# Adaptively modulated layer: gated convolution, causal attention, feed-forward, two layer norms

A Trainium2 kernel in Tile, and a series of changes to it. Each change is traced through the code, then its result is given.

The kernel runs one layer over 256 tokens: an input projection, a gated 31-tap convolution branch, an eight-head causal attention branch, a gated merge, a layer norm, a feed-forward block and a second layer norm. `chunk` loads weights, ScalarE and VectorE split them into a high and a low part, and `group` traces three TensorE matmuls per product into PSUM banks of tag "a" (six buffers) or "m" (two buffers). The generator `ada` builds thirteen modulation pieces beside this work; `chunk` advances it by `rates["ada"]`, and each finished piece queues a call in `later` that runs three ticks on, or sooner when `ada_until` forces it. SBUF tags such as `h14`, `acc` and `raw` are reused, and a tile gets its slot at its first write, in code order within the tag. Tracked reads and writes order the engines, with a few issue-order edges added by `order` and `issue_after`.

## The inputs

The reference program's inputs, by name, type and shape:

~~~text
x: float32 [1, 256, 2048]
c: float32 [1, 2048]
w_ada: float32 [1, 2048, 12288]
b_ada: float32 [1, 12288]
w_in: float32 [1, 2048, 9216]
conv_dw_w: float32 [1, 31, 1024]
conv_dw_b: float32 [1, 1024]
conv_ln_g: float32 [1, 1024]
conv_ln_b: float32 [1, 1024]
w_conv_out: float32 [1, 1024, 2048]
b_conv_out: float32 [1, 2048]
w_attn_out: float32 [1, 1024, 2048]
w_out: float32 [1, 2048, 2048]
ln1_g: float32 [1, 2048]
ln1_b: float32 [1, 2048]
w_up: float32 [1, 2048, 11264]
ffn_dw_w: float32 [1, 3, 5632]
ffn_dw_b: float32 [1, 5632]
w_down: float32 [1, 5632, 2048]
ln2_g: float32 [1, 2048]
ln2_b: float32 [1, 2048]
~~~

## The kernel

This version passes the check below.

~~~python
from collections import deque
from contextlib import ExitStack
import concourse.bass as bass
import concourse.tile as tile
from concourse import mybir
from concourse._compat import with_exitstack
F32 = mybir.dt.float32
F32R = mybir.dt.float32r
AF = mybir.ActivationFunctionType
OP = mybir.AluOpType
AX = mybir.AxisListType
PSUM = bass.MemoryType.PSUM
D = 2048
S = 256
KT = D // 128
CC = 1024
CT = CC // 128
CK = 31
H = 8
HD = 128
ROT = 32
FF = 5632
FT = FF // 128
EPS = 1e-5
ALPHA = 2.0 ** 0.25
QSCALE = HD ** -0.5
NEG = -1e30
@with_exitstack
def layer_kernel(ctx: ExitStack, tc: tile.TileContext, x, c, w_ada, b_ada, w_in, conv_dw_w, conv_dw_b,
                 conv_ln_g, conv_ln_b, w_conv_out, b_conv_out, w_attn_out, w_out, ln1_g, ln1_b,
                 w_up, ffn_dw_w, ffn_dw_b, w_down, ln2_g, ln2_b, k_ident, k_mask, k_rope, out):
    nc = tc.nc
    x = x[0]
    w_ada, b_ada, w_in, w_conv_out, w_attn_out, w_out, w_up, w_down = (
        t[0] for t in (w_ada, b_ada, w_in, w_conv_out, w_attn_out, w_out, w_up, w_down))
    conv_dw_w, ffn_dw_w = conv_dw_w[0], ffn_dw_w[0]
    ln2_g, ln2_b = ln2_g[0], ln2_b[0]
    cst = ctx.enter_context(tc.tile_pool(name="cst", bufs=1))
    big = ctx.enter_context(tc.tile_pool(name="big", bufs=1))
    st = ctx.enter_context(tc.tile_pool(name="st", bufs=5))
    wk = ctx.enter_context(tc.tile_pool(name="wk", bufs=2))
    ps = ctx.enter_context(tc.tile_pool(name="ps", bufs=2, space=PSUM))
    def pst(name, tag="m"):
        return ps.tile([128, 512], F32, tag=tag, name=name, bufs=6 if tag == "a" else 2)
    def slot(i, shape, dt, name):
        return big.tile(shape, dt, tag=f"h{i}", name=name)
    def traced():
        return nc.cur_bb.bb.instructions
    def order(a, b):
        tc.add_manual_dep(b, a.name, mybir.DependencyInfo(mybir.DependencyClass.NoSync, mybir.DependencyReason.DATA),
                          reason="issue order")
    lazy = set()
    def idle(op):
        lazy.add(op.ins.name)
    def keep_order(start, engines=(mybir.EngineType.DVE, mybir.EngineType.Activation)):
        last = {}
        for ins in list(traced())[start:]:
            if ins.engine in engines:
                if ins.engine in last:
                    order(last[ins.engine], ins)
                last[ins.engine] = ins
        return last
    def wide(i, dt, name):
        return [slot(i + j, [128, 8, 256], dt, f"{name}{j}") for j in range(2)]
    ident = cst.tile([128, 128], F32, name="ident")
    rows = slot(13, [128, 6, 128], F32, "rows")
    nc.scalar.dma_start(rows[0:16, 0], c.rearrange("o (r p) -> (o r) p", p=128))
    nc.scalar.dma_start(ident, k_ident)
    nc.scalar.dma_start(rows[0:96, 1], b_ada.rearrange("(r p) -> r p", p=128))
    xr = [slot(i, [128, D], F32, f"xr{i}") for i in (11, 16)]
    def load_x(a, b):
        prev = [i for i in traced() if i.engine == mybir.EngineType.SP][-1]
        for t in range(2):
            op = nc.sync.dma_start(xr[t][:, a * 128:b * 128], x[t * 128:(t + 1) * 128, a * 128:b * 128])
            order(prev, op.ins)
    def columns(name, i, n):
        p = pst(name + "_ps")
        nc.tensor.transpose(p[:, :n], rows[:n, i], ident[:n, :n])
        t = cst.tile([128, n], F32, name=name)
        return t, p[:, :n]
    def vec(ap):
        return ap.rearrange("o (r p) -> (o r) p", p=128)
    ccol, p = columns("ccol", 0, 16)
    nc.scalar.activation(ccol, p, AF.Silu)
    bada, p = columns("bada", 1, 96)
    nc.scalar.copy(bada, p)
    ones = cst.tile([128, 128], F32, name="ones")
    nc.gpsimd.memset(ones, 1.0)
    mask = cst.tile([128, 256], F32, name="mask")
    ropec = cst.tile([128, 256], F32, name="ropec")
    ropes = cst.tile([128, 256], F32, name="ropes")
    rows2 = wk.tile([44, 128], F32, name="rows2", bufs=1)
    def load_vectors():
        prev = [i for i in traced() if i.engine == mybir.EngineType.SP][-1]
        def put(dst, src):
            nc.gpsimd.dma_start(dst, src)
        r0 = 0
        for ap, n in ((conv_dw_b, 8), (conv_ln_g, 8), (conv_ln_b, 8), (b_conv_out, 16), (ln1_g, 16), (ln1_b, 16),
                      (ffn_dw_b, 44)):
            put(rows[r0:r0 + n, 2], vec(ap))
            r0 += n
        cwr = conv_dw_w.rearrange("k (r p) -> (k r) p", p=128)
        fwr = ffn_dw_w.rearrange("k (r p) -> (k r) p", p=128)
        put(rows[:, 3], cwr[:128])
        put(rows[:120, 4], cwr[128:])
        put(rows[:88, 5], fwr[:88])
        put(rows2, fwr[88:])
        put(mask, k_mask)
        put(ropec, k_rope[0])
        put(ropes, k_rope[1])
    xT = wide(0, F32, "xT")
    def turn_x(a, b, late=False):
        for k in range(a, b, 2):
            p = pst("px", "m")
            for j in range(2):
                for t in range(2):
                    op = nc.tensor.transpose(p[:, j * 256 + t * 128:j * 256 + t * 128 + 128],
                                             xr[t][:, (k + j) * 128:(k + j + 1) * 128], ident)
                    if late:
                        idle(op)
            nc.scalar.copy(xT[k // 8][:, k % 8:k % 8 + 2], p.rearrange("p (a b) -> p a b", a=2))
    def cwcol(k, t):
        i = k * CT + t
        return cw[i // 128][:, i % 128:i % 128 + 1]
    def fwcol(k, t):
        i = k * FT + t
        return fw[i // 88][:, i % 88:i % 88 + 1]
    mod = cst.tile([128, 96], F32, name="mod")
    ada_done = [0]
    pieces, spare, EA = [0], [0], 1
    LZ = 99
    later = []
    quiet = [False]
    cap = [9]
    def ada(cols, done, n=None):
        n = n or 1024 // len(cols)
        piece = pieces[0]
        pieces[0] += 1
        w = n * len(cols)
        m = 1024 // w
        acc_all = wk.tile([128, 1024], F32, tag="acc", name="acc", bufs=2)
        acc = acc_all[:, :w]
        row = cols[0] >= 5 * D
        if row:
            nc.gpsimd.memset(acc, 0.0)
            nc.gpsimd.dma_start(acc[0:1], b_ada[cols[0]:cols[0] + n].rearrange("(o n) -> o n", o=1))
        for k0 in range(0, KT, m):
            if piece < EA:
                raw = slot((8, 9, 10, 12, 14, 15)[spare[0] % 6], [128, 1024], F32, "araw")
                spare[0] += 1
            else:
                raw = st.tile([128, 1024], F32, tag="raw", name="araw")
            for j in range(m):
                src = w_ada[(k0 + j) * 128:(k0 + j + 1) * 128]
                if len(cols) == 2:
                    src = src[:, cols[0]:cols[0] + 4096].rearrange("p (a b) -> p a b", a=2)[:, :, :n]
                    nc.sync.dma_start(raw[:, j * w:(j + 1) * w].rearrange("p (a b) -> p a b", a=2), src)
                else:
                    nc.sync.dma_start(raw[:, j * w:(j + 1) * w], src[:, cols[0]:cols[0] + n])
            for j in range(m):
                k = k0 + j
                r = raw[:, j * w:(j + 1) * w]
                if not cols[0]:
                    h = acc_all[:, (k % 2) * 512:(k % 2) * 512 + 512]
                    if k < 2:
                        nc.vector.tensor_scalar(h, r, ccol[:, k:k + 1], None, OP.mult)
                    else:
                        nc.vector.scalar_tensor_tensor(h, r, ccol[:, k:k + 1], h, OP.mult, OP.add)
                    if k == KT - 1:
                        nc.vector.tensor_tensor(acc, acc, h, OP.add)
                elif k == 0 and not row:
                    nc.scalar.activation(acc, r, AF.Copy, scale=ccol[:, 0:1])
                else:
                    op = nc.vector.scalar_tensor_tensor(acc, r, ccol[:, k:k + 1], acc, OP.mult, OP.add)
                    if ada_done[0] >= LZ:
                        idle(op)
            yield 1.15 if k0 else 0.1
        later.append([3, lambda: done(acc, cols, n)])
        ada_done[0] += 1
        yield 0.3
    def to_columns(acc, cols, n, quick=False):
        w = n * len(cols)
        red = wk.tile([128, 8], F32, tag="red", name="red")
        junk = wk.tile([128, 128], F32, tag="junk", name="junk", bufs=1)
        for b in range(w // 512):
            p = pst("pa")
            for i in range(4):
                j = b * 4 + i
                nc.tensor.transpose(p[:, i * 128:(i + 1) * 128], acc[:, j * 128:(j + 1) * 128], ident)
            if quick:
                nc.vector.tensor_reduce(red[:, b * 4:b * 4 + 4], p.rearrange("p (a b) -> p a b", a=4), AX.X, OP.add)
            else:
                for i in range(4):
                    j = b * 4 + i
                    nc.scalar.activation(junk, p[:, i * 128:(i + 1) * 128], AF.Copy, accum_out=red[:, j:j + 1])
        m = n // 128
        for i, c0 in enumerate(cols):
            a = c0 // 128
            if (a // 16) % 3 == 0:
                nc.vector.tensor_tensor(mod[:, a:a + m], red[:, i * m:(i + 1) * m], bada[:, a:a + m], OP.add)
            else:
                nc.vector.scalar_tensor_tensor(mod[:, a:a + m], red[:, i * m:(i + 1) * m], 1.0, bada[:, a:a + m],
                                               OP.add, OP.add)
    uh, ul = wide(2, F32R, "uh"), wide(4, F32R, "ul")
    def split(hi, lo, src, tmp=None):
        nc.scalar.copy(hi, src)
        nc.vector.tensor_tensor(lo, src, hi.bitcast(F32), OP.subtract)
    def make_u(acc, cols, n):
        start = len(traced())
        to_columns(acc, cols, n, True)
        if not cols[0]:
            ready.append(chunk(in_src(0)[:128], 1024, True))
        for k in range(cols[0] // 128, cols[0] // 128 + n // 128):
            h, j = divmod(k, 8)
            t = wk.tile([128, 256], F32, tag="t", bufs=4, name="u")
            sc, sh = mod[:, 16 + k:17 + k], mod[:, k:k + 1]
            nc.scalar.activation(t, xT[h][:, j], AF.Identity, bias=sh, scale=sc)
            split(uh[h][:, j], ul[h][:, j], t)
        if not cols[0]:
            for ins in keep_order(start).values():
                head.enter_context(tc.issue_after(ins))
    ready, head = [], ExitStack()
    gate2 = []
    ada_q = deque()
    bg_q = deque()
    att_q = deque()
    for i in range(2):
        ada_q.append(ada([i * 256, D + i * 256], make_u, 256))
    for i in range(1, 4):
        ada_q.append(ada([i * 512, D + i * 512], make_u))
    g1 = cst.tile([128, 16], F32, name="g1")
    def make_g1(acc, cols, n):
        to_columns(acc, cols, n)
        a = cols[0] // 128
        nc.vector.tensor_scalar(g1[:, a - 32:a - 24], mod[:, a:a + 8], 1.0 / ALPHA, None, OP.mult)
    for i in range(2):
        ada_q.append(ada([2 * D + i * 1024], make_g1))
    u2h, u2l, after_ln1 = [], [], []
    def make_u2(acc, cols, n):
        to_columns(acc, cols, n)
        k0 = (cols[0] - 3 * D) // 128
        u2_cols(k0)
        after_ln1.append(k0)
        if normed[0] > k0:
            u2_tiles(k0, min(4, normed[0] - k0))
    x1 = []
    def x1_tokens():
        x1.extend(slot((8, 10)[t], [128, D], F32, f"x1_{t}") for t in range(2))
        for k in range(0, KT, 2):
            for j in range(2):
                h, i = divmod(k + j, 8)
                idle(nc.scalar.activation(xT[h][:, i], xT[h][:, i], AF.Identity, bias=l1b[:, k + j:k + j + 1],
                                     scale=l1g[:, k + j:k + j + 1]))
            yield 0.3
        yield 1.0
        for k in range(0, KT, 2):
            p = pst("px1")
            for t in range(2):
                for j in range(2):
                    nc.tensor.transpose(p[:, t * 256 + j * 128:t * 256 + j * 128 + 128],
                                        xT[(k + j) // 8][:, (k + j) % 8, t * 128:(t + 1) * 128], ident)
            for t in range(2):
                nc.scalar.copy(x1[t][:, k * 128:k * 128 + 256], p[:, t * 256:t * 256 + 256])
            yield 0.5
    normed = [0]
    us = cst.tile([128, 16], F32, name="us")
    ub = cst.tile([128, 16], F32, name="ub")
    def u2_cols(k0):
        ks = slice(k0, k0 + 4)
        t2, s2 = mod[:, 48 + k0:52 + k0], mod[:, 64 + k0:68 + k0]
        nc.vector.tensor_tensor(us[:, ks], l1g[:, ks], s2, OP.mult)
        nc.vector.tensor_tensor(ub[:, ks], l1b[:, ks], s2, OP.mult)
        nc.vector.tensor_tensor(ub[:, ks], ub[:, ks], t2, OP.add)
    def u2_tiles(k0, n=4):
        for k in range(k0, k0 + n):
            h, j = divmod(k, 8)
            t = wk.tile([128, 256], F32, tag="t", bufs=4, name="u2")
            if k < 2:
                nc.scalar.activation(u2h[h][:, j], xT[h][:, j], AF.Identity, bias=ub[:, k:k + 1], scale=us[:, k:k + 1])
                nc.scalar.activation(t, xT[h][:, j], AF.Identity, bias=ub[:, k:k + 1], scale=us[:, k:k + 1])
                nc.vector.tensor_tensor(u2l[h][:, j], t, u2h[h][:, j].bitcast(F32), OP.subtract)
                continue
            nc.scalar.activation(t, xT[h][:, j], AF.Identity, bias=ub[:, k:k + 1], scale=us[:, k:k + 1])
            split(u2h[h][:, j], u2l[h][:, j], t)
        if k0 + n == KT:
            bg_q.append(x1_tokens())
    for i in range(4):
        ada_q.append(ada([3 * D + i * 512, 4 * D + i * 512], make_u2))
    for i in range(2):
        ada_q.append(ada([5 * D + i * 1024], lambda acc, cols, n: gate2.append(acc)))
    def drain(q):
        while q:
            for _ in q[0]:
                pass
            q.popleft()
    def ada_until(n):
        while ada_done[0] < n:
            if next(ada_q[0], None) is None:
                ada_q.popleft()
        finish(ada_done[0] - n)
    def finish(keep=0):
        while len(later) > keep:
            later.pop(0)[1]()
    def tick():
        for e in later:
            e[0] -= 1
        while later and later[0][0] <= 0:
            later.pop(0)[1]()
    class Rate:
        def __init__(self):
            self.left = 0.0
        def step(self, q, amount):
            self.left += amount
            while q and self.left > 0:
                r = next(q[0], None)
                if r is None:
                    q.popleft()
                else:
                    self.left -= r
            if not q:
                self.left = 0.0
    rates = {"ada": 0.0, "bg": 0.0, "att": 0.7}
    r_ada, r_bg, r_att = Rate(), Rate(), Rate()
    def chunk(src, width, two=False):
        n = src.shape[0] // 128
        raw = st.tile([128, 1024], F32, tag="raw", name="wraw")[:, :n * width]
        if n > 1:
            nc.sync.dma_start(raw.rearrange("p (j c) -> p j c", j=n), src.rearrange("(j p) c -> p j c", j=n))
        elif two:
            nc.sync.dma_start(raw.rearrange("p (a b) -> p a b", a=2), src)
        else:
            nc.sync.dma_start(raw, src)
        if not quiet[0]:
            tick()
        wh = st.tile([128, 1024], F32R, tag="wh", name="wh", bufs=3)[:, :n * width]
        wl = st.tile([128, 1024], F32R, tag="wl", name="wl", bufs=3)[:, :n * width]
        nc.scalar.copy(wh, raw)
        nc.vector.tensor_tensor(wl, raw, wh.bitcast(F32), OP.subtract)
        if ada_done[0] < cap[0] and not quiet[0]:
            r_ada.step(ada_q, rates["ada"])
        r_att.step(att_q, rates["att"])
        r_bg.step(bg_q, rates["bg"])
        return wh, wl
    def feat(banks, part, wh, wl, ah, al, first, last):
        for i in range(len(banks) * part, len(banks) * (part + 1)):
            o = banks[i // 2][:, (i % 2) * 256:(i % 2) * 256 + 256]
            cs = slice(i * 128, (i + 1) * 128)
            nc.tensor.matmul(o, wh[:, cs], ah, start=first and i % 2 == 0, stop=False, skip_group_check=True)
            nc.tensor.matmul(o, wh[:, cs], al, start=False, stop=False, skip_group_check=True)
            nc.tensor.matmul(o, wl[:, cs], ah, start=False, stop=last, skip_group_check=True)
    def toks(banks, part, wh, wl, ah, al, first, last):
        ts = slice(part * 128, (part + 1) * 128)
        m, width = len(banks) // 2, wh.shape[1]
        for n in range(m):
            cs = slice(n * 512, min((n + 1) * 512, width))
            o = banks[part * m + n][:, :cs.stop - cs.start]
            nc.tensor.matmul(o, ah[:, ts], wh[:, cs], start=first, stop=False)
            nc.tensor.matmul(o, al[:, ts], wh[:, cs], start=False, stop=False)
            nc.tensor.matmul(o, ah[:, ts], wl[:, cs], start=False, stop=last)
    def group(rows, src, ah, al, fn, two=False, tags="aaaa", need=None, ready=(), hold=0, width=None):
        banks = [pst(f"acc{i}{t}", t) for i, t in enumerate(tags)]
        held, width = [], width or 256 * len(tags)
        ready, n = list(ready), 1024 // width
        for k in range(rows[0], rows[-1] + 1, n):
            for j in range(k, k + n):
                if need:
                    need(j)
            w = ready.pop(0) if ready else chunk(src[k * 128:(k + n) * 128], width, two)
            for j in range(n):
                cs = slice(j * width, (j + 1) * width)
                held.append((w[0][:, cs], w[1][:, cs], ah(k + j), al(k + j), k + j == rows[0],
                             k + j == rows[-1]))
            if k == rows[0] and len(rows) > 1 or rows[-1] - hold < k + n - 1 < rows[-1]:
                continue
            start = len(traced())
            for part in range(2):
                for h in held:
                    fn(banks, part, *h)
            if hold and k + n > rows[-1]:
                keep_order(start, (mybir.EngineType.PE,))
            held = []
        return banks
    lin = slot(6, [128, 8, 256], F32, "lin")
    gat = slot(7, [128, 8, 256], F32, "gat")
    qk = [slot(8, [128, 8, 256], F32, "q"), slot(9, [128, 8, 256], F32, "k")]
    v = slot(10, [128, 2, 1024], F32, "v")
    hcs = []
    gates = [None, None]
    def flat(t):
        return t.rearrange("p a b -> p (a b)")
    def in_src(g):
        if g < 2:
            return w_in[:, :2 * CC].rearrange("k (a b) -> k a b", a=2)[:, :, g * 512:(g + 1) * 512]
        return w_in[:, g * 1024:(g + 1) * 1024]
    def store(g):
        if g < 2:
            return [flat(lin)[:, g * 1024:g * 1024 + 512], flat(lin)[:, g * 1024 + 512:g * 1024 + 1024],
                    flat(gat)[:, g * 1024:g * 1024 + 512], flat(gat)[:, g * 1024 + 512:g * 1024 + 1024]]
        if g < 4:
            return [flat(qk[g - 2])[:, i * 512:(i + 1) * 512] for i in range(4)]
        if g == 4:
            return [flat(v)[:, i * 512:(i + 1) * 512] for i in range(4)]
        i, j = divmod(g - 5, 2)
        if gates[i] is None:
            gates[i] = wide((14, 12)[i], F32, f"g{'ab'[i]}")
        return [flat(gates[i][j])[:, b * 512:(b + 1) * 512] for b in range(4)]
    def uk(t):
        return lambda k: t[k // 8][:, k % 8]
    seen = set()
    def in_item(g, k0, k1):
        banks = group(list(range(k0, k1)), in_src(g), uk(uh), uk(ul), toks if g == 4 else feat, two=g < 2,
                      need=lambda k: ada_until(1 if k < 2 else k // 4 + 2), ready=ready)
        dst = store(g)
        last = k1 == KT
        with tc.high_priority():
            for i in range(4):
                if g in seen:
                    nc.vector.tensor_tensor(dst[i], banks[i], dst[i], OP.add)
                else:
                    nc.scalar.copy(dst[i], banks[i])
        if last and g >= 5:
            for i in range(4):
                nc.scalar.activation(dst[i], dst[i], AF.Sigmoid)
        seen.add(g)
        if last:
            if g < 2:
                if not hcs:
                    hcs.append(slot(11, [128, 8, 286], F32, "hc"))
                    nc.vector.memset(hcs[0][:, :, 0:30], 0.0)
                hc = hcs[0]
                a = slice(g * 4, g * 4 + 4)
                nc.scalar.activation(gat[:, a], gat[:, a], AF.Sigmoid)
                nc.vector.tensor_tensor(hc[:, a, 30:286], lin[:, a], gat[:, a], OP.mult)
                bg_q.append(conv(g))
                if g == 1:
                    bg_q.append(conv_norm())
            elif g < 4:
                att_q.append(rope(g - 2))
            elif g == 4:
                att_q.append(attention())
    cacc, chi = [None], []
    pr = wk.tile([128, 2, 2, 256], F32, name="pr", bufs=1)
    def conv(g):
        hc = hcs[0]
        if g == 0:
            cacc[0] = slot(16, [128, 8, 256], F32, "cacc")
        for c0 in (g * 4, g * 4 + 2):
            o = cacc[0][:, c0:c0 + 2]
            for k in range(CK):
                if c0 == 6 and k == CK - 10:
                    quiet[0] = True
                if k == 0:
                    for i in range(2):
                        nc.scalar.activation(o[:, i], hc[:, c0 + i, 0:256], AF.Identity, bias=cb[:, c0 + i:c0 + i + 1],
                                             scale=cwcol(0, c0 + i))
                    continue
                for i in range(2):
                    src, w = hc[:, c0 + i, k:k + 256], cwcol(k, c0 + i)
                    if k % 6 == 0:
                        nc.vector.scalar_tensor_tensor(o[:, i], src, w, o[:, i], OP.mult, OP.add)
                    else:
                        nc.scalar.activation(pr[:, k % 2, i], src, AF.Copy, scale=w)
                if k % 6:
                    nc.vector.tensor_tensor(o, o, pr[:, k % 2], OP.add)
                yield 0.65
    def conv_norm():
        a = cacc[0]
        pm = pst("pm")
        for t in range(CT):
            nc.tensor.matmul(pm[:, :256], ones, a[:, t], start=t == 0, stop=t == CT - 1)
        mean, rstd = pr[:, 0, 0], pr[:, 0, 1]
        nc.scalar.activation(mean, pm[:, :256], AF.Copy, scale=1.0 / CC)
        yield 0.8
        pv = pst("pv")
        sq = slot(7, [128, 8, 256], F32, "sq")
        CN = 4
        for t in range(0, CT, CN):
            ts = slice(t, t + CN)
            nc.vector.tensor_tensor(a[:, ts], a[:, ts], mean[:, None, :].to_broadcast([128, CN, 256]), OP.subtract)
            nc.scalar.activation(sq[:, ts], a[:, ts], AF.Square)
            for j in range(t, t + CN):
                nc.tensor.matmul(pv[:, :256], ones, sq[:, j], start=j == 0, stop=j == CT - 1)
        nc.scalar.activation(mean[:, 0:1], sq[:, 7, 0:1], AF.Sqrt)
        yield 2.7
        nc.vector.tensor_scalar(rstd, pv[:, :256], 1.0 / CC, EPS, OP.mult, OP.add)
        nc.scalar.activation(rstd, rstd, AF.Sqrt)
        yield 0.8
        nc.vector.reciprocal(rstd, rstd)
        yield 2.5
        chi.append(slot(7, [128, 8, 256], F32R, "chi"))
        chi.append(slot(8, [128, 8, 256], F32R, "clo"))
        for t, n in ((0, 1), (1, 1), (2, 2), (4, 2), (6, 2)):
            ts = slice(t, t + n)
            nc.vector.tensor_tensor(a[:, ts], a[:, ts], rstd[:, None, :].to_broadcast([128, n, 256]), OP.mult)
            for j in range(t, t + n):
                nc.scalar.activation(a[:, j], a[:, j], AF.Silu, bias=clb[:, j:j + 1], scale=clg[:, j:j + 1])
            split(chi[0][:, ts], chi[1][:, ts], a[:, ts])
        yield 5.6
        quiet[0] = False
    rps = []
    def rope(i):
        t = qk[i]
        if not rps:
            rps.append(slot(6, [128, 2, 2, 2, 256], F32, "rp"))
        rp = rps[0][:, i]
        for j in range(4):
            a = j * 32
            nc.gpsimd.dma_start(rp[a:a + 32, 0], t[0:32, 2 * j:2 * j + 2])
            nc.gpsimd.dma_start(rp[a:a + 16, 1], t[16:32, 2 * j:2 * j + 2])
            nc.gpsimd.dma_start(rp[a + 16:a + 32, 1], t[0:16, 2 * j:2 * j + 2])
        yield 0.1
        nc.vector.tensor_tensor(rp[:, 0], rp[:, 0], ropec[:, None, :].to_broadcast([128, 2, 256]), OP.mult)
        nc.vector.tensor_tensor(rp[:, 1], rp[:, 1], ropes[:, None, :].to_broadcast([128, 2, 256]), OP.mult)
        nc.vector.tensor_tensor(rp[:, 0], rp[:, 0], rp[:, 1], OP.add)
        for j in range(4):
            nc.gpsimd.dma_start(t[0:32, 2 * j:2 * j + 2], rp[j * 32:j * 32 + 32, 0])
        yield 1.8
    oh = []
    def attention():
        q, k = qk
        pp = slot(7, [128, 5, 384], F32, "pp")
        oh.append(slot(6, [128, 8, 256], F32R, "ohi"))
        def head(h):
            s01 = pst("s01")
            s0, s1 = s01[:, 0:128], s01[:, 128:384]
            nc.tensor.matmul(s0, q[:, h, 0:128], k[:, h, 0:128], start=True, stop=True)
            nc.tensor.matmul(s1, q[:, h, 128:256], k[:, h], start=True, stop=True)
            p = pp[:, h % 2]
            nc.vector.tensor_tensor(p[:, 0:128], s0, mask[:, 128:256], OP.add)
            nc.vector.tensor_tensor(p[:, 128:384], s1, mask, OP.add)
            mx = wk.tile([128, 6], F32, tag="mx", name="mx")
            nc.vector.tensor_reduce(mx[:, 0:1], p[:, 0:128], AX.X, OP.max)
            nc.vector.tensor_reduce(mx[:, 1:2], p[:, 128:384], AX.X, OP.max)
            nc.vector.tensor_scalar(mx[:, 2:4], mx[:, 0:2], -QSCALE, None, OP.mult)
            rg = (p[:, 0:128], p[:, 128:384])
            for i in range(2):
                nc.scalar.activation(rg[i], rg[i], AF.Exp, bias=mx[:, 2 + i:3 + i], scale=QSCALE,
                                     accum_out=mx[:, 4 + i:5 + i])
            nc.vector.reciprocal(mx[:, 4:6], mx[:, 4:6])
            for i in range(2):
                nc.scalar.activation(rg[i], rg[i], AF.Copy, scale=mx[:, 4 + i:5 + i])
        def turn(h):
            tp = pst("tp")
            for a in range(3):
                nc.tensor.transpose(tp[:, a * 128:(a + 1) * 128], pp[:, h % 2, a * 128:(a + 1) * 128], ident)
            nc.scalar.copy(pp[:, 2 + h % 3], tp[:, :384])
        def tail(h):
            pt = pp[:, 2 + h % 3]
            o = pst("po")
            hs = slice(h * 128, (h + 1) * 128)
            nc.tensor.matmul(o[:, :256], v[:, 0, hs], pt[:, 0:256], start=True, stop=False, skip_group_check=True)
            nc.tensor.matmul(o[:, 128:256], v[:, 1, hs], pt[:, 256:384], start=False, stop=True,
                             skip_group_check=True)
            split(oh[0][:, h], q[:, h], o[:, :256])
        for h in range(H + 2):
            if h < H:
                head(h)
                yield 1.2
            if 0 < h <= H:
                turn(h - 1)
                yield 0.2
            if h > 1:
                tail(h - 2)
                yield 0.2
        oh.append(slot(9, [128, 8, 256], F32R, "olo"))
        for i in range(4):
            cs = slice(i * 512, (i + 1) * 512)
            nc.vector.tensor_copy(flat(oh[1])[:, cs], flat(q)[:, cs])
    ra0 = 1.0
    G0 = 4
    ra, rb = 0.35, 1.5
    items = [(g, 0, 2, 1.0, 0.0) for g in range(G0)] + [(g, 2, 4, ra0, 0.0) for g in range(G0)]
    items += [(g, 0, 4, ra0, 0.0) for g in range(G0, 9)]
    items += [(0, 4, 8, ra0, 0.0), (1, 4, 8, ra0, 0.0), (2, 4, 12, ra0, 0.0), (3, 4, 12, ra0, 0.0),
              (0, 8, KT, ra0, 0.0), (1, 8, KT, ra, rb), (2, 12, KT, ra, rb), (3, 12, KT, ra, rb)]
    items += [(g, 4, KT, ra, rb) for g in range(4, 9)]
    for _ in range(8):
        next(ada_q[0])
    load_x(0, 4)
    turn_x(0, 4)
    ada_until(1)
    plan = {}
    for i, n in enumerate((5, 4, 6)):
        plan.setdefault(n, []).append(lambda i=i: load_x(4 * i + 4, 4 * i + 8))
    plan.setdefault(6, []).append(load_vectors)
    for i, n in enumerate((8, 11, 12)):
        plan.setdefault(n, []).append(lambda i=i: turn_x(4 * i + 4, 4 * i + 8, True))
    for i, (g, k0, k1, ra, rb) in enumerate(items):
        rates["ada"], rates["bg"] = ra, rb
        in_item(g, k0, k1)
        head.close()
        ready.clear()
        for f in plan.get(i, ()):
            f()
        if i == 12:
            vecs, p = columns("vecs", 2, 116)
            nc.scalar.copy(vecs, p)
            cb, clg, clb, bco, l1g, l1b, fb = (vecs[:, a:b] for a, b in
                                               ((0, 8), (8, 16), (16, 24), (24, 40), (40, 56), (56, 72), (72, 116)))
            cw = []
            for i, n in ((3, 128), (4, 120)):
                t, p = columns(f"cw{i}", i, n)
                nc.scalar.copy(t, p)
                cw.append(t)
            fw0, p = columns("fw0", 5, 88)
            nc.scalar.copy(fw0, p)
            p = pst("fw1_ps")
            nc.tensor.transpose(p[:, :44], rows2, ident[:44, :44])
            fw1 = cst.tile([128, 44], F32, name="fw1")
            nc.scalar.copy(fw1, p[:, :44])
            fw = [fw0, fw1]
    drain(att_q)
    rates["ada"] = 0.45
    ga, gb = gates
    for g in range(2):
        banks = group(list(range(8)), w_attn_out[:, g * 1024:(g + 1) * 1024], lambda k: oh[0][:, k],
                      lambda k: oh[1][:, k], feat)
        for i in range(4):
            b = flat(gb[g])[:, i * 512:(i + 1) * 512]
            nc.vector.tensor_tensor(b, banks[i], b, OP.mult)
    rates["ada"] = 0.75
    mh, ml = wide(2, F32R, "mh"), wide(4, F32R, "ml")
    for g in range(2):
        src = w_conv_out[:, g * 1024:(g + 1) * 1024]
        banks = group(list(range(8)), src, lambda k: chi[0][:, k], lambda k: chi[1][:, k], feat)
        for i in range(4):
            cs = slice(i * 512, (i + 1) * 512)
            a, b = flat(ga[g])[:, cs], flat(gb[g])[:, cs]
            for j in range(2):
                t = 2 * i + j
                nc.vector.scalar_tensor_tensor(ga[g][:, t], banks[i][:, j * 256:j * 256 + 256],
                                               bco[:, g * 8 + t:g * 8 + t + 1], ga[g][:, t], OP.add, OP.mult)
            nc.vector.tensor_tensor(a, a, b, OP.add)
            split(flat(mh[g])[:, cs], flat(ml[g])[:, cs], a)
    ln1 = slot(9, [128, 4, 256], F32, "ln1")
    m0, la, lb, lc = (ln1[:, i] for i in range(4))
    def stats(t):
        d = xT[t // 8][:, t % 8]
        sq = wk.tile([128, 256], F32, tag="t", bufs=4, name="sq1")
        nc.scalar.activation(sq, d, AF.Square)
        nc.tensor.matmul(stat[0], ones, d, start=t == 0, stop=t == KT - 1, skip_group_check=True)
        nc.tensor.matmul(stat[1], ones, sq, start=False, stop=t == KT - 1, skip_group_check=True)
        return sq
    def ln1_tiles():
        for t in range(8):
            nc.vector.tensor_tensor(xT[0][:, t], xT[0][:, t], m0, OP.subtract)
            stats(t)
            yield 0.34
    up_src = w_up.rearrange("k (a b) -> k a b", a=2)
    NB = 9
    rates["bg"] = 0.5
    rates["ada"] = 0.9
    cuts = (0, 8, 12, 16)
    for t0, t1 in zip(cuts, cuts[1:]):
        nt = t1 - t0
        if t1 == 16:
            rates["ada"] = 0.6
        banks = group(list(range(KT)), w_out[:, t0 * 128:t1 * 128], uk(mh), uk(ml), feat, tags="a" * (nt // 2),
                      hold=4 if t1 == 16 else 0)
        if t1 == 16:
            rates["ada"] = 0.0
            for k in range(3):
                src = up_src[k * 128:(k + 1) * 128, :, 0:512]
                ready.append(chunk(src, 1024, True))
            zone = len(traced())
        for i in range(nt):
            t = t0 + i
            d = xT[t // 8][:, t % 8]
            nc.vector.scalar_tensor_tensor(d, banks[i // 2][:, (i % 2) * 256:(i % 2) * 256 + 256], g1[:, t:t + 1], d,
                                           OP.mult, OP.add)
        if t0 == 0:
            pm = pst("pm0")
            for t in range(2):
                nc.tensor.matmul(pm[:, :256], ones, xT[0][:, t], start=t == 0, stop=t == 1)
            nc.scalar.activation(m0, pm[:, :256], AF.Copy, scale=1.0 / 256)
            for h in range(2):
                nc.vector.tensor_tensor(xT[1][:, h * 4:h * 4 + 4], xT[1][:, h * 4:h * 4 + 4],
                                        m0[:, None, :].to_broadcast([128, 4, 256]), OP.subtract)
            pms = pst("pms")
            stat = [pms[:, :256], pms[:, 256:]]
            bg_q.append(ln1_tiles())
        else:
            for t in range(t0, t1):
                sq = stats(t)
        if t0 == 8:
            nc.scalar.activation(lc[:, 0:1], sq[:, 0:1], AF.Sqrt)
            ada_until(NB)
            drain(bg_q)
    def norm(k, n, center):
        o = xT[k // 8][:, k % 8:k % 8 + n]
        op = nc.vector.tensor_tensor(o, o, (lc if center else la)[:, None, :].to_broadcast([128, n, 256]),
                                     OP.subtract if center else OP.mult)
        if k >= 2:
            idle(op)
    def norm_rest():
        for k in range(2, KT):
            norm(k, 1, True)
            norm(k, 1, False)
            if k // 4 * 4 in after_ln1:
                u2_tiles(k, 1)
            normed[0] = k + 1
            yield 1.0
    def normed_until(k):
        while normed[0] <= k:
            next(rest)
    nc.scalar.activation(lb, stat[0], AF.Square, scale=1.0 / D)
    nc.vector.tensor_scalar(la, stat[1], 1.0 / D, EPS / ALPHA ** 2, OP.mult, OP.add)
    nc.scalar.activation(lc, stat[0], AF.Copy, scale=1.0 / D)
    nc.vector.tensor_tensor(la, la, lb, OP.subtract)
    nc.scalar.activation(la, la, AF.Sqrt)
    norm(0, 2, True)
    nc.vector.reciprocal(la, la)
    norm(0, 1, False)
    norm(1, 1, False)
    u2h += wide(14, F32R, "u2h")
    u2l += wide(12, F32R, "u2l")
    u2_tiles(0, 2)
    last = keep_order(zone)
    normed[0] = 2
    after = ExitStack()
    for ins in last.values():
        after.enter_context(tc.issue_after(ins))
    rest = norm_rest()
    bg_q.append(rest)
    NP = 7
    free = [2, 3, 4, 5, 6, 7, 9, 11, 16]
    pslots, hslots = free[:NP], free[NP:] + free[:NP] + [0, 1]
    part, hid = {}, []
    hist = []
    def up_need(k):
        normed_until(k)
        ada_until(max(NB, k // 4 + 8))
    def up_item(g, k0, k1):
        src = up_src[:, :, g * 512:(g + 1) * 512]
        banks = group(list(range(k0, k1)), src, uk(u2h), uk(u2l), feat, two=True, tags=("aaaa", "aamm")[len(hist) % 2],
                      need=up_need, ready=() if hist else ready)
        hist.append(g)
        fresh = g not in part
        if k1 < KT or not fresh:
            if fresh:
                part[g] = slot(pslots[g], [128, 8, 256], F32, "part")
            p = part[g]
            for i in range(4):
                pc = flat(p)[:, i * 512:(i + 1) * 512]
                if fresh:
                    nc.scalar.copy(pc, banks[i])
                else:
                    nc.vector.tensor_tensor(pc, banks[i], pc, OP.add)
        if k1 < KT:
            return
        hid.append(slot(hslots[g], [128, 8, 256], F32R, "hid"))
        for i in range(4):
            f = g * 4 + i
            a, val = (banks[j // 2][:, (j % 2) * 256:(j % 2) * 256 + 256] if fresh else p[:, j] for j in (i, i + 4))
            t = wk.tile([128, 256], F32, tag="t", bufs=4, name="ffa")
            nc.scalar.activation(t, a, AF.Identity, bias=fb[:, f:f + 1], scale=fwcol(2, f))
            nc.vector.scalar_tensor_tensor(t[:, 1:256], a[:, 0:255], fwcol(1, f), t[:, 1:256], OP.mult, OP.add)
            nc.vector.scalar_tensor_tensor(t[:, 2:256], a[:, 0:254], fwcol(0, f), t[:, 2:256], OP.mult, OP.add)
            nc.scalar.activation(t, t, AF.Silu)
            nc.vector.tensor_tensor(t, t, val, OP.mult)
            split(hid[g][:, i], hid[g][:, 4 + i], t)
    cap[0] = 99
    rates["bg"] = 0.5
    fitems = [(g, 0, 8) for g in range(NP)]
    fitems += [(g, 8 if g < NP else 0, KT) for g in range(FT // 4)]
    for i, it in enumerate(fitems):
        rates["ada"] = 0.72 if ada_done[0] < 11 else 0.35
        up_item(*it)
        after.close()
        rates["bg"] = 0.3
    drain(bg_q)
    lrows = [slot(i, [128, D], F32, n) for i, n in ((14, "l2g"), (15, "l2b"))]
    for r, src in zip(lrows, (ln2_g, ln2_b)):
        nc.gpsimd.dma_start(r, bass.AP(tensor=src.tensor, offset=src.offset, ap=[[0, 128], [1, D]]))
    l2g, l2b = lrows
    g2row = slot(12, [128, D], F32, "g2row")
    inv = cst.tile([128, 1], F32, name="inv")
    nc.vector.memset(inv, 1.0 / ALPHA)
    def gate_row(k):
        if k != FT - 8:
            return
        drain(ada_q)
        finish()
        for i in range(4):
            p = pst("pg")
            nc.tensor.matmul(p, ones, gate2[i // 2][:, (i % 2) * 512:(i % 2) * 512 + 512], start=True, stop=True)
            nc.scalar.activation(g2row[:, i * 512:i * 512 + 512], p, AF.Identity, bias=inv, scale=1.0 / ALPHA)
    def finish_rows(t):
        mv = cst.tile([128, nc.vector.BN_AGGR_DIM], F32, name=f"mv{t}")
        nc.vector.bn_aggr(mv, bst[t])
        rs = cst.tile([128, 1], F32, name=f"rs{t}")
        nc.vector.tensor_scalar(rs, mv[:, 1:2], EPS / ALPHA ** 2, None, OP.add)
        nc.scalar.activation(rs, rs, AF.Sqrt)
        start = len(traced())
        edge = (0, 1024, 2048) if t == 0 else (0, 1152, 1728, 2048)
        for cs in map(slice, edge, edge[1:]):
            nc.vector.scalar_tensor_tensor(x1[t][:, cs], x1[t][:, cs], mv[:, 0:1], l2g[:, cs], OP.subtract, OP.mult)
            if t == 0 and cs.start == 0:
                continue
            if cs.stop == edge[1 if t else 2]:
                nc.vector.reciprocal(rs, rs)
            for ds in (cs,) if t else map(slice, edge, edge[1:]):
                nc.vector.scalar_tensor_tensor(x1[t][:, ds], x1[t][:, ds], rs, l2b[:, ds], OP.mult, OP.add)
                nc.sync.dma_start(out[0, t * 128:(t + 1) * 128, ds], x1[t][:, ds])
        if t:
            keep_order(start, (mybir.EngineType.DVE,))
    C2 = 1792
    rates["ada"] = 0.35
    nst = [0, 0]
    bst = [cst.tile([128, 4 if C2 == 1536 else 5, nc.vector.BN_STATS_DIM], F32, name=f"bst{t}") for t in range(2)]
    for g, (c0, c1) in enumerate(((0, 1024), (1024, C2), (C2, 2048))):
        banks = group(list(range(FT)), w_down[:, c0:c1], lambda k: hid[k // 4][:, k % 4],
                      lambda k: hid[k // 4][:, 4 + k % 4], toks, tags=("aaaa", "mm" if C2 == 1536 else "mmaa", "aa")[g], width=c1 - c0,
                      hold=12 if g == 2 else 0,
                      need=None if g else gate_row)
        if g == 0:
            yt = slot(13, [128, 4, 512], F32, "yt")
        m = len(banks) // 2
        for t in range(2):
            for n in range(m):
                cs = slice(c0 + n * 512, min(c0 + (n + 1) * 512, c1))
                y = yt[:, 2 * t + n, :cs.stop - cs.start]
                nc.vector.tensor_tensor(y, banks[m * t + n][:, :cs.stop - cs.start], g2row[:, cs], OP.mult)
                nc.vector.tensor_tensor(x1[t][:, cs], x1[t][:, cs], y, OP.add)
                nc.vector.bn_stats(bst[t][:, nst[t]], x1[t][:, cs])
                nst[t] += 1
            if g == 2:
                finish_rows(t)
    for engine, w in ((mybir.EngineType.DVE, 8), (mybir.EngineType.Activation, 2),
                      (mybir.EngineType.PE, 1)):
        seq = [i for i in traced() if i.engine == engine]
        for n, i in enumerate(seq):
            if w and n >= w and i.name in lazy:
                order(seq[n - w], i)
_INS = ['x', 'c', 'w_ada', 'b_ada', 'w_in', 'conv_dw_w', 'conv_dw_b', 'conv_ln_g', 'conv_ln_b',
        'w_conv_out', 'b_conv_out', 'w_attn_out', 'w_out', 'ln1_g', 'ln1_b',
        'w_up', 'ffn_dw_w', 'ffn_dw_b', 'w_down', 'ln2_g', 'ln2_b']
_OUTS = [((1, 256, 2048), 'float32')]
def _constants():
    import numpy as np
    pos = np.arange(S, dtype=np.float32)
    inv = np.float32(500000.0) ** (-np.arange(0, ROT, 2, dtype=np.float32) / np.float32(ROT))
    ang = (pos[:, None] * inv[None, :].astype(np.float32)).astype(np.float32)
    cos, sin = np.cos(ang).T, np.sin(ang).T
    rope = np.stack([np.concatenate([cos, cos] * 4), np.concatenate([-sin, sin] * 4)]).astype(np.float32)
    mask = np.zeros((128, 256), np.float32)
    mask[:, 128:] = np.where(np.arange(128)[None, :] <= np.arange(128)[:, None], 0.0, NEG)
    return {"k_ident": np.eye(128, dtype=np.float32), "k_mask": mask, "k_rope": rope}
def kernel(**inputs):
    import numpy as _np
    import concourse.bacc as _bacc
    import concourse.tile as _tile
    from concourse import mybir as _mybir
    from concourse.bass_utils import run_bass_kernel_spmd as _run
    nc = _bacc.Bacc("TRN2", target_bir_lowering=False, num_devices=1)
    consts = _constants()
    arrays, args = {}, []
    for name in _INS + list(consts):
        a = _np.ascontiguousarray(inputs[name] if name in inputs else consts[name])
        arrays[f"in_{name}_dram"] = a
        args.append(nc.dram_tensor(f"in_{name}_dram", a.shape, _mybir.dt.from_np(a.dtype), kind="ExternalInput").ap())
    for i, (shape, dtype) in enumerate(_OUTS):
        dt = _mybir.dt.from_np(_np.dtype(dtype))
        args.append(nc.dram_tensor(f"out_{i}_dram", shape, dt, kind="ExternalOutput").ap())
    with _tile.TileContext(nc, schedule_with_timeline_sim=True) as tc:
        layer_kernel(tc, *args)
    r = _run(nc, [arrays], core_ids=[0])
    return r.results[0]["out_0_dram"]
~~~

## The check

Each version is built for the chip and then run in the instruction-level simulator with its race detector on. The run must end, and the outputs must be finite and agree with the reference within bounds. A version can fail by a data race (a PSUM bank conflict among them), a semaphore race, a deadlock, NaN or inf, wrong values, a read of memory that it has not written, or a refusal by the build. The simulator fills memory that was never written with NaN and refuses most reads of bytes that still belong to an earlier tile. Tile gives a tile its slot at its first write; tiles of one tag take their slots in the order in which the code first writes them, while other ready work may be reordered; a deadlock over slots is found when the kernel is built.

## Change 1, to the kernel above

~~~diff
--- before.py
+++ after.py
@@ -181,7 +181,6 @@
     def to_columns(acc, cols, n, quick=False):
         w = n * len(cols)
         red = wk.tile([128, 8], F32, tag="red", name="red")
-        junk = wk.tile([128, 128], F32, tag="junk", name="junk", bufs=1)
         for b in range(w // 512):
             p = pst("pa")
             for i in range(4):
@@ -192,7 +191,7 @@
             else:
                 for i in range(4):
                     j = b * 4 + i
-                    nc.scalar.activation(junk, p[:, i * 128:(i + 1) * 128], AF.Copy, accum_out=red[:, j:j + 1])
+                    nc.scalar.activation(p[:, i * 128:(i + 1) * 128], p[:, i * 128:(i + 1) * 128], AF.Copy, accum_out=red[:, j:j + 1])
         m = n // 128
         for i, c0 in enumerate(cols):
             a = c0 // 128
~~~

The change drops the `junk` tile and lets each accumulating `activation` in `to_columns` write its copy back over the PSUM columns of `p` that it reads. Two things are to be checked: whether each in-place write to `p` is a legal PSUM write that leaves the sum in `red` unaltered, and whether the next matmul or transpose into that bank overwrites what ScalarE left there.

`p` is a `[128, 512]` F32 PSUM tile, and the four transposes of each `b` fill its 512 columns before the four activations are traced. Activation `i` reads 128 columns and writes the same 128 as 4-byte words, which the Trainium skill's page "PSUM — Partial Sum Buffer" allows ScalarE to do. The four slices are disjoint. `accum_out` adds the function's results, whose values do not depend on where the copy lands, into column `j` of `red`. So the write is legal and the eight sums are unaltered.

The function is `AF.Copy` with no scale or bias, so every word receives the fp32 value it already held. The same page states that a ScalarE write neither sets nor clears `has_written`. The bank's data and bits are therefore what the transposes left. The next "m" tile gets the slot only after these activations, which are accessors of `p`, and a matmul with `start=True` there clears the bits and overwrites. No later value depends on the in-place copy.

Verdict: it passes the check.

Result: the version passed the check.

## Change 2, to the kernel above

~~~diff
--- before.py
+++ after.py
@@ -478,8 +478,10 @@
             ts = slice(t, t + CN)
             nc.vector.tensor_tensor(a[:, ts], a[:, ts], mean[:, None, :].to_broadcast([128, CN, 256]), OP.subtract)
             nc.scalar.activation(sq[:, ts], a[:, ts], AF.Square)
-            for j in range(t, t + CN):
-                nc.tensor.matmul(pv[:, :256], ones, sq[:, j], start=j == 0, stop=j == CT - 1)
+        for n in (4, 2):
+            nc.vector.tensor_tensor(sq[:, :n], sq[:, :n], sq[:, n:2 * n], OP.add)
+        for j in range(2):
+            nc.tensor.matmul(pv[:, :256], ones, sq[:, j], start=j == 0, stop=j == 1)
         nc.scalar.activation(mean[:, 0:1], sq[:, 7, 0:1], AF.Sqrt)
         yield 2.7
         nc.vector.tensor_scalar(rstd, pv[:, :256], 1.0 / CC, EPS, OP.mult, OP.add)
~~~

The change folds the eight squared tiles of `sq` to two with VectorE adds in `conv_norm`, then sums those two into `pv` with two matmuls instead of eight. Two things are to be checked: whether `sq[:, :2]` holds each of the eight squares exactly once when the matmuls read it, and whether `sq[:, 7, 0:1]` still holds a valid square for the `Sqrt` that follows.

Both passes of the `t` loop come first: ScalarE writes `sq[:, 0:4]`, then `sq[:, 4:8]`. With `n` = 4 VectorE adds slices 4 to 7 onto 0 to 3; with `n` = 2 it adds slices 2 and 3 onto 0 and 1. Slice 0 then holds squares 0, 4, 2 and 6, and slice 1 holds 1, 5, 3 and 7. Each add's output equals its first input element for element, and its second input is disjoint. Tracked reads and writes of `sq` order squares, adds and matmuls. The two matmuls, with `start=j == 0` and `stop=j == 1`, therefore sum each square once, 1024 terms for `1.0 / CC`.

The adds write only slices 0 to 3. Slice 7 is read by the first add and never rewritten, so `sq[:, 7, 0:1]` is still a written, non-negative square. Its `Sqrt` lands in `mean[:, 0:1]`, after both subtractions that read `mean`. No `yield` lies between `pst("pv")` and the matmuls, so `pv` keeps its place among the "m" tiles.

Verdict: it passes the check.

Result: the version passed the check.

## Change 3, to the kernel above

~~~diff
--- before.py
+++ after.py
@@ -610,7 +610,7 @@
             nc.scalar.copy(fw1, p[:, :44])
             fw = [fw0, fw1]
     drain(att_q)
-    rates["ada"] = 0.45
+    rates["ada"] = 0.35
     ga, gb = gates
     for g in range(2):
         banks = group(list(range(8)), w_attn_out[:, g * 1024:(g + 1) * 1024], lambda k: oh[0][:, k],
@@ -618,7 +618,7 @@
         for i in range(4):
             b = flat(gb[g])[:, i * 512:(i + 1) * 512]
             nc.vector.tensor_tensor(b, banks[i], b, OP.mult)
-    rates["ada"] = 0.75
+    rates["ada"] = 0.5
     mh, ml = wide(2, F32R, "mh"), wide(4, F32R, "ml")
     for g in range(2):
         src = w_conv_out[:, g * 1024:(g + 1) * 1024]
@@ -764,7 +764,7 @@
     fitems = [(g, 0, 8) for g in range(NP)]
     fitems += [(g, 8 if g < NP else 0, KT) for g in range(FT // 4)]
     for i, it in enumerate(fitems):
-        rates["ada"] = 0.72 if ada_done[0] < 11 else 0.35
+        rates["ada"] = 0.62 if ada_done[0] < 11 else 0.35
         up_item(*it)
         after.close()
         rates["bg"] = 0.3
~~~

The change lowers `rates["ada"]` in the `w_attn_out`, `w_conv_out` and early `up_item` phases, so modulation pieces are traced later. Two things are to be checked: whether `g1` is fully written before the `w_out` epilogues read it, and whether the last `make_u2` can get its "m" banks for `to_columns` without waiting on an "aamm" group whose matmuls need its `u2h` columns.

`ada_until(5)` guarantees piece 5 during item `(0, 8, KT, ra0, 0.0)`. Piece 7, the second for `make_g1`, is queued 17.65 + 17.35 = 35.0 of rate later, plus a debt below 1.15. At least 47 chunks at 0.35 run before `quiet` is set, then 16 at 0.35, 16 at 0.5 and seven `w_out` chunks at 0.9: 36.35. Three ticks on, `g1` is complete, ahead of the first epilogue.

`cap` holds `ada_q` within 0.9 of piece 9 until the up loop, and piece 11 is queued 35.0 later. Items 0 to 6 trace 5 + 6 × 8 = 53 chunks; item 7, `(0, 8, KT)` with "aamm", first writes its banks after chunk 55. To come earlier, `make_u2` had to be queued by chunk 52, but 52 × 0.62 = 32.24. So `up_need(12)` calls it inside item 7.

Its `pst("pa")` finds both "m" buffers held by `banks[2]` and `banks[3]`. They free after the matmuls of `k` = 12 to 15, which read `u2h[1][:, 4:8]`, computed from those transposes: a circle.

Verdict: it deadlocks.

Result: the version deadlocked.

~~~text
DeadlockException: Deadlock detected!
Tile l2g_14151 (needed by I-14153, InstDMACopy from kernel.py::774) is waiting for a slot of tag 'h14' of pool 'big' (bufs=1); all of that tag's slots are held by u2h0_7971.
Tile acc_11851 (needed by I-11852, InstMemset from kernel.py::145) is waiting for a slot of tag 'acc' (without tag= or offset=, a tile's tag is its name) of pool 'wk' (bufs=2); all of that tag's slots are held by acc_10070, acc_9033.
Tile l2b_14152 (needed by I-14154, InstDMACopy from kernel.py::774) is waiting for a slot of tag 'h15' of pool 'big' (bufs=1); all of that tag's slots are held by u2h1_7972.
Tile pa_10025 (needed by I-10026, InstMatmult from kernel.py::189) is waiting for a slot of tag 'm' of pool 'ps' (bufs=2); all of that tag's slots are held by acc2m_9895, acc3m_9896.
[cut]
~~~

## Change 4, to the kernel above

~~~diff
--- before.py
+++ after.py
@@ -149,14 +149,15 @@
                 raw = slot((8, 9, 10, 12, 14, 15)[spare[0] % 6], [128, 1024], F32, "araw")
                 spare[0] += 1
             else:
-                raw = st.tile([128, 1024], F32, tag="raw", name="araw")
+                raw = st.tile([128, 1024], F32, tag="araw", name="araw", bufs=3)
+            eng = nc.sync if piece < EA else nc.gpsimd
             for j in range(m):
                 src = w_ada[(k0 + j) * 128:(k0 + j + 1) * 128]
                 if len(cols) == 2:
                     src = src[:, cols[0]:cols[0] + 4096].rearrange("p (a b) -> p a b", a=2)[:, :, :n]
-                    nc.sync.dma_start(raw[:, j * w:(j + 1) * w].rearrange("p (a b) -> p a b", a=2), src)
+                    eng.dma_start(raw[:, j * w:(j + 1) * w].rearrange("p (a b) -> p a b", a=2), src)
                 else:
-                    nc.sync.dma_start(raw[:, j * w:(j + 1) * w], src[:, cols[0]:cols[0] + n])
+                    eng.dma_start(raw[:, j * w:(j + 1) * w], src[:, cols[0]:cols[0] + n])
             for j in range(m):
                 k = k0 + j
                 r = raw[:, j * w:(j + 1) * w]
~~~

The change gives the `ada` weight loads after the first piece their own three-buffer tag `araw` and issues them from `nc.gpsimd`, while `raw` keeps five buffers. Two things are to be checked: whether all pools, with the `araw` buffers added, fit in the usable SBUF of a partition, and whether the `araw` loads can share the GpSimd queue with the `load_vectors` and `rope` transfers without a circular wait.

A tag takes its largest tile times its buffers. In `big`, sixteen tags need 8 KiB and `h11` needs 8.9375 KiB for `hc`: 136.9375 KiB. In `st`, `raw` keeps 5 × 4 = 20 KiB, `wh` and `wl` take 12 KiB each, and the new tag `araw` adds 3 × 4 = 12 KiB: 56 KiB. In `wk`, `acc` takes 8, `t` 4, `pr` 4, `rows2` and `junk` 0.5 each, and `red` and `mx` two 32-byte buffers each: 17.125 KiB.

These three pools come to 210.06 KiB. The Trainium skill's page "SBUF — State Buffer" gives about 208 KiB usable per partition, and `cst` needs room as well, 3 KiB of it for `mask`, `ropec` and `ropes` alone. `wk` is opened after `cst`, `big` and `st`, so it is the pool that finds too little space.

The GpSimd queue would carry the `araw` loads beside the `load_vectors` and `rope` transfers. A circular wait there is a matter for scheduling, and the pools are refused inside `layer_kernel`, before the context exits and schedules anything.

Verdict: the build refuses it.

Result: the version was refused by the build.

~~~text
ValueError: Not enough space for pool "wk" with 17.125 kb per partition, max_allocated=0 in MemoryType.SB. There was 7.53125 kb per partition left
  Pool allocated at kernel.py:41
  line 867, in kernel: layer_kernel(tc, *args)
~~~

## Change 5, to the kernel above

~~~diff
--- before.py
+++ after.py
@@ -610,7 +610,7 @@
             nc.scalar.copy(fw1, p[:, :44])
             fw = [fw0, fw1]
     drain(att_q)
-    rates["ada"] = 0.45
+    rates["ada"] = 0.1
     ga, gb = gates
     for g in range(2):
         banks = group(list(range(8)), w_attn_out[:, g * 1024:(g + 1) * 1024], lambda k: oh[0][:, k],
@@ -618,7 +618,7 @@
         for i in range(4):
             b = flat(gb[g])[:, i * 512:(i + 1) * 512]
             nc.vector.tensor_tensor(b, banks[i], b, OP.mult)
-    rates["ada"] = 0.75
+    rates["ada"] = 0.5
     mh, ml = wide(2, F32R, "mh"), wide(4, F32R, "ml")
     for g in range(2):
         src = w_conv_out[:, g * 1024:(g + 1) * 1024]
@@ -764,7 +764,7 @@
     fitems = [(g, 0, 8) for g in range(NP)]
     fitems += [(g, 8 if g < NP else 0, KT) for g in range(FT // 4)]
     for i, it in enumerate(fitems):
-        rates["ada"] = 0.72 if ada_done[0] < 11 else 0.35
+        rates["ada"] = 0.62 if ada_done[0] < 11 else 0.35
         up_item(*it)
         after.close()
         rates["bg"] = 0.3
~~~

The change cuts `rates["ada"]` to 0.1 for `w_attn_out`, 0.5 for `w_conv_out` and 0.62 for early `up_item` calls. Two things are to be checked: whether the last `make_u2` traces its "m"-tag transposes where no open "aamm" group both holds those banks and needs its `u2h` columns, and whether both `make_g1` calls precede the `w_out` epilogues that read `g1`.

`cap` holds `ada_q` within 0.9 of piece 9 until the up loop. Piece 11, which carries the last `make_u2`, is queued 17.65 + 17.35 = 35.0 of rate later. Items 0 to 6 trace 5 + 6 × 8 = 53 chunks, since `ready` supplies three. Item 7, `(0, 8, KT)` with "aamm", first writes `banks[2]` and `banks[3]` after chunk 55. A queued call waits three ticks, so it had to be queued by chunk 52, and 52 × 0.62 = 32.24. `up_need(12)` therefore calls it inside item 7.

There `pst("pa")` needs an "m" buffer, and item 7 holds both. They free after its adds into `part[0]`, which need the matmuls of `k` = 12 to 15. Those read `u2h[1][:, 4:8]`, computed from `mod`, from `red` and so from the waiting transposes. The circle is closed.

`g1` is sound: piece 7 needs under 36.15 after piece 5, and 47 × 0.35 + 16 × 0.1 + 16 × 0.5 + 12 × 0.9 = 36.85 arrives within the first `w_out` group.

Verdict: it deadlocks.

Result: the version deadlocked.

~~~text
DeadlockException: Deadlock detected!
Tile l2g_14151 (needed by I-14153, InstDMACopy from kernel.py::774) is waiting for a slot of tag 'h14' of pool 'big' (bufs=1); all of that tag's slots are held by u2h0_7971.
Tile acc_11881 (needed by I-11882, InstMemset from kernel.py::145) is waiting for a slot of tag 'acc' (without tag= or offset=, a tile's tag is its name) of pool 'wk' (bufs=2); all of that tag's slots are held by acc_10070, acc_9072.
Tile l2b_14152 (needed by I-14154, InstDMACopy from kernel.py::774) is waiting for a slot of tag 'h15' of pool 'big' (bufs=1); all of that tag's slots are held by u2h1_7972.
Tile pa_10025 (needed by I-10026, InstMatmult from kernel.py::189) is waiting for a slot of tag 'm' of pool 'ps' (bufs=2); all of that tag's slots are held by acc2m_9895, acc3m_9896.
[cut]
~~~

## Change 6, to the kernel above

~~~diff
--- before.py
+++ after.py
@@ -610,7 +610,7 @@
             nc.scalar.copy(fw1, p[:, :44])
             fw = [fw0, fw1]
     drain(att_q)
-    rates["ada"] = 0.45
+    rates["ada"] = 0.35
     ga, gb = gates
     for g in range(2):
         banks = group(list(range(8)), w_attn_out[:, g * 1024:(g + 1) * 1024], lambda k: oh[0][:, k],
@@ -618,7 +618,7 @@
         for i in range(4):
             b = flat(gb[g])[:, i * 512:(i + 1) * 512]
             nc.vector.tensor_tensor(b, banks[i], b, OP.mult)
-    rates["ada"] = 0.75
+    rates["ada"] = 0.5
     mh, ml = wide(2, F32R, "mh"), wide(4, F32R, "ml")
     for g in range(2):
         src = w_conv_out[:, g * 1024:(g + 1) * 1024]
@@ -649,7 +649,7 @@
     up_src = w_up.rearrange("k (a b) -> k a b", a=2)
     NB = 9
     rates["bg"] = 0.5
-    rates["ada"] = 0.9
+    rates["ada"] = 0.75
     cuts = (0, 8, 12, 16)
     for t0, t1 in zip(cuts, cuts[1:]):
         nt = t1 - t0
~~~

The change lowers `rates["ada"]` in the `w_attn_out`, `w_conv_out` and `w_out` phases, leaving more modulation work to `ada_until(NB)`. Two things are to be checked: whether `make_g1` has written every column of `g1` before the `w_out` epilogues read it, and whether the pieces forced by `ada_until(NB)` need at most two `acc` buffers before `finish` traces their readers.

`ada_until(5)` guarantees piece 5 in item `(0, 8, KT, ra0, 0.0)`; piece 7, the second for `make_g1`, is queued 35.0 of rate later, plus a debt below 1.15. At least 47 chunks at 0.35 precede `quiet`, then come 16 at 0.35, 16 at 0.5 and nine `w_out` chunks at 0.75: 36.8. Three ticks on is the twelfth of that group's sixteen chunks, so all of `g1` is traced before the first epilogue.

After that, `ada_until(NB)` completes whatever is left of pieces 8 and 9, and tag `acc` has two buffers. It stops at `ada_done` 9, and `finish(0)` traces every queued `make_u2`. `pms` holds one "m" buffer then; the other serves the transposes that release `acc`.

The up loop keeps 0.72. Piece 11 is queued under 36.15 after piece 9, so by chunk 51 (36.72), and called by chunk 54. Items 0 to 6 trace 53 chunks, and item 7's "aamm" group first writes its banks after chunk 55, so the last `make_u2` gets "m" first.

Verdict: it passes the check.

Result: the version passed the check.

## Change 7, to the kernel above

~~~diff
--- before.py
+++ after.py
@@ -610,7 +610,7 @@
             nc.scalar.copy(fw1, p[:, :44])
             fw = [fw0, fw1]
     drain(att_q)
-    rates["ada"] = 0.45
+    rates["ada"] = 0.1
     ga, gb = gates
     for g in range(2):
         banks = group(list(range(8)), w_attn_out[:, g * 1024:(g + 1) * 1024], lambda k: oh[0][:, k],
@@ -618,7 +618,7 @@
         for i in range(4):
             b = flat(gb[g])[:, i * 512:(i + 1) * 512]
             nc.vector.tensor_tensor(b, banks[i], b, OP.mult)
-    rates["ada"] = 0.75
+    rates["ada"] = 0.5
     mh, ml = wide(2, F32R, "mh"), wide(4, F32R, "ml")
     for g in range(2):
         src = w_conv_out[:, g * 1024:(g + 1) * 1024]
@@ -764,7 +764,7 @@
     fitems = [(g, 0, 8) for g in range(NP)]
     fitems += [(g, 8 if g < NP else 0, KT) for g in range(FT // 4)]
     for i, it in enumerate(fitems):
-        rates["ada"] = 0.72 if ada_done[0] < 11 else 0.35
+        rates["ada"] = 0.9 if ada_done[0] < 11 else 0.35 if i < 2 * NP else 0.35
         up_item(*it)
         after.close()
         rates["bg"] = 0.3
~~~

The change slows `ada` during `w_attn_out` and `w_conv_out` and speeds it to 0.9 in `up_item` until eleven pieces are done; the added conditional has equal branches. Two things are to be checked: whether the last `make_u2` gets its "m" banks before an "aamm" group that needs its `u2h` columns takes them, and whether `g1` is complete before the `w_out` epilogues.

Piece 11 is queued 17.65 + 17.35 = 35.0 of rate after piece 9, plus a debt below 1.15, so by chunk 41 of the up loop (41 × 0.9 = 36.9), and called by chunk 44. Item 0 traces five chunks and each of items 1 to 13 eight, so chunks 38 to 45 are item 5, an "aamm" group over `k` 0 to 7. If it already holds both "m" buffers, `pa` waits. Of `u2h` and `u2l`, item 5 reads only `u2h[0]` and `u2l[0]`, filled by pieces 8 and 9, which `ada_until(NB)` guaranteed, so its copies into `part[5]` free the buffers without `pa`. Item 7, which needs `k` 12 to 15, first writes its banks after chunk 55, behind `pa`.

`make_g1` serves pieces 6 and 7. Piece 7 is queued under 36.15 after piece 5, which `ada_until(5)` guarantees in item `(0, 8, KT, ra0, 0.0)`. At least 47 chunks at 0.35 precede `quiet`; 16 at 0.1, 16 at 0.5 and twelve `w_out` chunks at 0.9 bring the sum to 36.85. Three ticks on is the fifteenth of that group's sixteen chunks, so `g1` is complete before its epilogue.

Verdict: it passes the check.

Result: the version passed the check.
